# A change to a kernel

A Trainium2 kernel in Tile. Each change is traced through the code before it is run; then its result is given, and at the end why.

## The inputs

From the reference program:

~~~python
D_MODEL = 2048
BATCH = 1
SEQ = 256
DEPTH = 1
N_META = 16
BLOCK = 128
PAD = BLOCK - N_META
EPS = 1e-6
MASK_VALUE = -1e30
FOX_HEADS = 8
FOX_HEAD_DIM = D_MODEL // 16
FOX_WIDTH = FOX_HEADS * FOX_HEAD_DIM
GLA_HEADS = 4
GLA_KEY_WIDTH = D_MODEL // 2
GLA_VAL_WIDTH = D_MODEL
GLA_DK = GLA_KEY_WIDTH // GLA_HEADS
GLA_DV = GLA_VAL_WIDTH // GLA_HEADS
GLA_RANK = 16
GLA_TAU = 16.0
GLA_CHUNK = 64
D_FF = 4 * D_MODEL
SPLITS = (FOX_WIDTH, FOX_WIDTH, FOX_WIDTH, FOX_HEADS,
          GLA_KEY_WIDTH, GLA_KEY_WIDTH, GLA_VAL_WIDTH, GLA_VAL_WIDTH, GLA_RANK,
          D_MODEL, D_MODEL)
D_IN_PROJ = 3 * FOX_WIDTH + FOX_HEADS + 2 * GLA_KEY_WIDTH + 2 * GLA_VAL_WIDTH + GLA_RANK + 2 * D_MODEL
kernel_name = "fox_gla_gated_hybrid_block"
_drawn_inputs = setup_inputs
def setup_inputs(seed: int = 0) -> dict:
    key = jax.random.key(seed)
    ks = jax.random.split(key, 16)
    nrm = lambda k, shape, fan_in: jax.random.normal(k, shape, jnp.float32) * (fan_in ** -0.5)
    gain = lambda k, shape: 1.0 + 0.02 * jax.random.normal(k, shape, jnp.float32)
    return {
        "x": jax.random.normal(ks[0], (BATCH, SEQ, D_MODEL), jnp.float32),
        "meta_tokens": jax.random.normal(ks[1], (N_META, D_MODEL), jnp.float32),
        "norm_mix_g": gain(ks[2], (DEPTH, D_MODEL)),
        "w_in": nrm(ks[3], (DEPTH, D_MODEL, D_IN_PROJ), D_MODEL),
        "b_forget": jax.random.uniform(ks[4], (DEPTH, FOX_HEADS), jnp.float32, 1.0, 5.0),
        "w_alpha2": nrm(ks[5], (DEPTH, GLA_RANK, GLA_KEY_WIDTH), GLA_RANK),
        "b_alpha": 0.01 * jax.random.normal(ks[6], (DEPTH, GLA_KEY_WIDTH), jnp.float32),
        "gla_norm_g": gain(ks[7], (DEPTH, GLA_VAL_WIDTH)),
        "w_o_fox": nrm(ks[8], (DEPTH, FOX_WIDTH, D_MODEL), FOX_WIDTH),
        "w_o_gla": nrm(ks[9], (DEPTH, GLA_VAL_WIDTH, D_MODEL), GLA_VAL_WIDTH),
        "w_out": nrm(ks[10], (DEPTH, D_MODEL, D_MODEL), D_MODEL),
        "norm_mlp_g": gain(ks[11], (DEPTH, D_MODEL)),
        "w_ff1": nrm(ks[12], (DEPTH, D_MODEL, D_FF), D_MODEL),
        "w_ff2": nrm(ks[13], (DEPTH, D_FF, D_MODEL), D_FF),
        "final_norm_g": gain(ks[14], (D_MODEL,)),
    }
def setup_inputs(seed=0):
    import zlib
    import numpy as np
    out = dict(_drawn_inputs(seed))
    spreads = {}
    factors = {'norm_mix_g': 3.667,
     'b_alpha': 8.0,
     'gla_norm_g': 8.0,
     'norm_mlp_g': 11.643,
     'final_norm_g': 7.759}
    for name, (base, spread) in spreads.items():
        noise = np.random.default_rng([zlib.crc32(name.encode()), seed]).standard_normal(out[name].shape)
        drawn = base * np.exp(spread * noise) if base else spread * noise
        out[name] = __import__('jax').numpy.asarray(drawn.astype(out[name].dtype))
    for name, factor in factors.items():
        out[name] = (out[name] * factor).astype(out[name].dtype)
    return out
~~~

## The kernel

This version passes the check below. Parts that the changes do not touch are left out, as marked.

~~~python
from contextlib import ExitStack, nullcontext
import concourse.bass as bass
import concourse.tile as tile
from concourse import mybir
from concourse._compat import with_exitstack
F32 = mybir.dt.float32
F32R = mybir.dt.float32r
BF16 = mybir.dt.bfloat16
I32 = mybir.dt.int32
AF = mybir.ActivationFunctionType
ALU = mybir.AluOpType
AX = mybir.AxisListType
PSUM = bass.MemoryType.PSUM
P = 128
D = 2048
KT = D // P
NM = 16
NT = 256
NA = NM + NT
EPS = 1e-6
FOX_H, FOX_D = 8, 128
GLA_H, GLA_DK, GLA_DV = 4, 256, 512
C = 64
K0 = NM + C
D_FF = 8192
NG = 4
MASKED = -1e30
BIG = 3.0e38
# ... lines 29 to 34 stand in the diff
O_GA, O_GF, O_GG = 9224, 9240, 11288
def stream():
    s = []
    for h in range(GLA_H):
        gates = [("in", O_GR + 512 * h + 128 * i, 0) for i in range(4)]
        keys = [("in", O_GK + 256 * h + 128 * i, 0) for i in range(2)]
        queries = [("in", O_GQ + 256 * h + 128 * i, 0) for i in range(2)]
        s += gates + queries + keys if h == 0 else keys + queries
        s += [("in", O_GV + 512 * h + 128 * i, 0) for i in range(4)]
        if h > 0:
            s += gates
    for h in range(FOX_H):
# ... lines 47 to 55 stand in the diff
        s += [("fox", 128 * j, 0)]
        s += [("gla", 128 * j, 0), ("gla", 128 * (j + 1), 0)]
    s += [("out", 128 * j, 0) for j in range(KT)]
    for g in range(NG):
        s += [("ff1", 2048 * g + 128 * j, 0) for j in range(KT)]
# ... lines 61 to 63 left out
def trunk(ctx: ExitStack, tc: tile.TileContext, hT, w_small, w_all, consts, w_alpha2, out):
    nc = tc.nc
    serial = [0]
    def nm(s):
        serial[0] += 1
        return f"{s}_{serial[0]}"
    const = ctx.enter_context(tc.tile_pool(name="const", bufs=1))
    keep = ctx.enter_context(tc.tile_pool(name="keep", bufs=1))
    wp = ctx.enter_context(tc.tile_pool(name="wp", bufs=5))
    tmp = ctx.enter_context(tc.tile_pool(name="tmp", bufs=2))
    dram = ctx.enter_context(tc.tile_pool(name="dram", bufs=1, space=bass.MemoryType.DRAM))
    pg = ctx.enter_context(tc.tile_pool(name="pg", bufs=3, space=PSUM))
    px = ctx.enter_context(tc.tile_pool(name="px", bufs=5, space=PSUM))
    cum = ExitStack()
    lin = cum.enter_context(tc.tile_pool(name="lin", bufs=1))
    def bank(pool, s):
        return pool.tile([P, 512], F32, tag="bank", name=nm(s))
    waiting = []
    def later(n, fn):
        waiting.append([n, fn])
    def issued():
        for e in list(waiting):
            e[0] -= 1
            if e[0] <= 0:
                waiting.remove(e)
                e[1]()
# ... lines 90 to 92 left out
    chunk = [0]
    HK = KT // 2
    def pair(meta=False, low=False):
        n = HK * P
        w = wp.tile([P, 2 * n + 64], F32R, tag="w", name=nm("w"))
        a, b = (0, 20) if meta else (56, 56) if low else (24, 24)
        return [w[:, at : at + n].rearrange("p (k m) -> p k m", m=P) for at in (a, n + b)]
    def weight_half(c, i, hi=None, meta=False, low=False):
        raw = wp.tile([P, HK * P], F32, tag="raw", name=nm("raw"), bufs=RAW)
        upper, lo = pair(meta, low)
        if hi is None:
            hi = upper
        def step(k0, n):
            k = slice(k0, k0 + n)
            cols = slice(k0 * P, (k0 + n) * P)
            nc.sync.dma_start(raw[:, cols], w_all[c][:, i * HK * P + cols.start : i * HK * P + cols.stop])
            r = raw.rearrange("p (k m) -> p k m", m=P)[:, k, :]
            copied = nc.scalar.copy(hi[:, k, :], r).ins
            nc.vector.tensor_tensor(lo[:, k, :], r, hi[:, k, :].bitcast(F32), op=ALU.subtract)
            return copied
        return hi, lo, step
    def next_weights(keep_hi=None, meta=False, low=False):
# ... lines 115 to 117 left out
        for i in range(2):
            hi, lo, step = weight_half(c, i, None if keep_hi is None else keep_hi[:, HK * i : HK * (i + 1), :], meta, low)
            copied = step(0, HK)
# ... lines 121 to 123 left out
    behind = []
    def made(copied, units=2):
        for e in list(behind):
            e[0] -= units
            if e[0] <= 0:
                behind.remove(e)
                with tc.issue_after(copied):
                    e[1]()
    def wide_weights(c0, q, low=False, pairs=False):
        k0 = 4 * q
        parts = []
        for i in range(2):
            raw = wp.tile([P, HK * P], F32, tag="raw", name=nm("raw"), bufs=RAW)
            hi, lo = (t.rearrange("p k m -> p (k m)").rearrange("p (k c m) -> p k c m", k=2, m=P) for t in pair(low=low))
            r = raw.rearrange("p (c k m) -> p c k m", k=2, m=P)
            cols = slice((k0 + 2 * i) * P, (k0 + 2 * i + 2) * P)
# ... lines 140 to 146 left out
            copied = nc.scalar.copy(hi, r).ins
# ... lines 148 to 151 left out
    def steps(ap):
        return ap.rearrange("p (i a e) -> p a i e", a=4, e=4)
# ... lines 154 to 156 left out
        nc.tensor.matmul(steps(ps), hi, steps(row(x)), start=first, stop=False)
# ... lines 158 to 165 left out
    def gemm2(w, x, k0=0, nk=KT, pool=None, last=None):
        ps = bank(pool or pg, "ps")
        for k in range(nk):
            hi, lo = w(k0 + k)
            if last is None or k < nk - 1:
                mac2(ps, hi, lo, x[:, k], k == 0, k == nk - 1)
            else:
                nc.tensor.matmul(steps(ps), hi, steps(row(x[:, k])), start=False, stop=False)
                nc.tensor.matmul(steps(ps[:, 0:NT]), lo, steps(last), start=False, stop=True)
        issued()
        return ps
    def token_rows(x, n, between=None, nk=KT, **kw):
        pts = [[bank(px, "pt") for _ in range(2)] for _ in range(n)]
        for i, q in [(i, q) for i in range(n) for q in range(nk // 4 - 1)] + [(i, nk // 4 - 1) for i in range(n)]:
            w = wide_weights(chunk[0] + 4 * i, q, **kw)
            for k in range(4 * q, 4 * q + 4):
                hi, lo = w(k)
                for t, ps in enumerate(pts[i]):
                    xh, xl = (x[:, k, o, P * t : P * t + P] for o in range(2))
                    nc.tensor.matmul(steps(ps), xh, steps(hi), start=(k == 0), stop=False)
                    nc.tensor.matmul(steps(ps), xh, steps(lo), start=False, stop=False)
                    nc.tensor.matmul(steps(ps), xl, steps(hi), start=False, stop=(k == nk - 1))
                if between and k == 9:
                    between()
        chunk[0] += 4 * n * nk // KT
        issued()
# ... lines 192 to 204 stand in the diff
                                    both[32 * c : 32 * c + 32, 0:n].rearrange("s (i e) -> s i e", i=4))
# ... lines 206 to 213 stand in the diff
                      for o in range(2))
            split_to(hi, lo, back[:, :, t])
    def gemm_all(w):
        ps = bank(pg, "psa")
        for k in range(KT):
# ... lines 219 to 221 left out
        issued()
        return ps
    def join(ps):
        b = tmp.tile([P, NM], F32, tag="join", name=nm("join"))
        nc.scalar.copy(b, ps[:, NA : NA + NM])
        nc.vector.tensor_tensor(ps[:, 0:NM], ps[:, 0:NM], b, op=ALU.add)
    def total(ps, t=None):
        b = tmp.tile([P, NT], F32, tag="evb", name=nm("evb"), bufs=1)
        nc.scalar.copy(b, ps[:, NT:512])
        if t is None:
            t = tmp.tile([P, NT], F32, tag="evt", name=nm("evt"), bufs=4)
        nc.vector.tensor_tensor(t, ps[:, 0:NT], b, op=ALU.add)
        return t
    def split_to(dst_hi, dst_lo, src):
        nc.scalar.copy(dst_hi, src)
        nc.vector.tensor_tensor(dst_lo, src, dst_hi.bitcast(F32), op=ALU.subtract)
    def split(pool, tag, src, bufs=None):
        kw = {} if bufs is None else {"bufs": bufs}
        hi = pool.tile(list(src.shape), F32R, tag=tag + "h", name=nm(tag + "h"), **kw)
        lo = pool.tile(list(src.shape), F32R, tag=tag + "l", name=nm(tag + "l"), **kw)
# ... lines 242 to 251 left out
    def halves(n):
        return [scratch[0].tile([P, NA], F32R, tag=t, name=nm(t), bufs=1)[:, 0:n] for t in ("csh", "csl")]
    def root_of_sums(y, ps, part, v, scale):
        hi, lo = halves(y.shape[-1])
        split_to(hi, lo, part)
# ... lines 257 to 259 left out
    def root(y, ps, v, r, scale):
        nc.vector.tensor_scalar(v, ps, scale, EPS, op0=ALU.mult, op1=ALU.add)
        nc.vector.tensor_scalar(r.bitcast(I32), v.bitcast(I32), 1, None, op0=ALU.logical_shift_right)
        nc.vector.tensor_scalar(y.bitcast(I32), r.bitcast(I32), -1.0, 1597463007.0, op0=ALU.mult, op1=ALU.add)
        for _ in range(3):
            nc.vector.tensor_tensor(r, y, y, op=ALU.mult)
            nc.vector.scalar_tensor_tensor(r, r, -0.5, v, op0=ALU.mult, op1=ALU.mult)
            nc.vector.scalar_tensor_tensor(y, r, 1.5, y, op0=ALU.add, op1=ALU.mult)
# ... lines 268 to 274 stand in the diff
    x_hi, x_lo = x_row[:, :, 0:NA], x_row[:, :, NA:]
    x = x_row[:, :, NM : NM + 2 * NT].rearrange("p k (o t) -> p k o t", t=NT)
    X_LO = slice(NM, NM + NA)
    cons = const.tile([P, 425], F32, name="cons")
    ident, scan = cons[:, 0:P], cons[:, P : P + NA]
    ggn, ba, bf = cons[:, 400:416], cons[:, 416:424], cons[:, 424:425]
    room = keep.tile([P, KT * 2 * NT + 64], F32, tag="s2", name="room")
    at_room = [0]
    def take(*shape):
        n = 1
        for d in shape:
            n *= d
        ap = room[:, at_room[0] : at_room[0] + n]
        at_room[0] += n
        if len(shape) == 2:
            ap = ap.rearrange("p (a b) -> p a b", b=shape[1])
# ... lines 291 to 298 stand in the diff
    sqs = [take(4, NA) for _ in range(2)]
    acc = take(4, NA)
    meta = take(KT, NM)
    def first_weights(c0, n, k0):
        raw = wp.tile([P, HK * P], F32, tag="raw", name=nm("raw"), bufs=RAW)
        hi, lo = pair()
        r, hi, lo = (t[:, 0 : 2 * n * P].rearrange("p (c k m) -> p c k m", k=2, m=P)
                     for t in (raw, hi.rearrange("p k m -> p (k m)"), lo.rearrange("p k m -> p (k m)")))
        def load(c, m):
            return nc.sync.dma_start(r[:, c : c + m], w_all[c0 + c : c0 + c + m, :, k0 * P : (k0 + 2) * P].rearrange(
                "c p (k m) -> p c k m", m=P))
        def cut(c, m, ks=slice(0, 2)):
            cs = slice(c, c + m)
            i = nc.scalar.copy(hi[:, cs, ks], r[:, cs, ks])
            nc.vector.tensor_tensor(lo[:, cs, ks], r[:, cs, ks], hi[:, cs, ks].bitcast(F32), op=ALU.subtract)
            return i.ins
        return hi, lo, load, cut
    def load_h(eng, k0, n):
        eng.dma_start(h[:, k0 : k0 + n, :], hT[:, k0 : k0 + n, :])
    def square(q):
        sq = acc if q == 0 else sqs[q % 2]
        nc.scalar.activation(sq, h[:, 4 * q : 4 * q + 4, 0:NA], AF.Square)
        if q:
            nc.vector.tensor_tensor(acc, acc, sq, op=ALU.add)
    stages = {}
    def load_stage(s, part):
        c0, n = ((0, 4), (4, 3))[part]
# ... lines 326 to 333 left out
    for cols in (NT, NT, NT, NT):
# ... lines 335 to 339 left out
    for s in range(KT // 2):
# ... lines 341 to 345 left out
        for kk in range(2):
# ... lines 347 to 355 left out
            elif kk == 0:
                for w, n in ((wa, 4), (wb, 3)):
                    copied = w[3](0, n)
        if s == 0:
            wa[3](2, 2)
            for kk in range(2):
                copied = wb[3](0, 3, slice(kk, kk + 1))
        at = [(w[0][:, c], w[1][:, c]) for w, n in ((wa, 4), (wb, 3)) for c in range(n)]
# ... lines 364 to 372 left out
        if s < KT // 2 - 1:
            groups = [range(4), range(4, NF)] if s else [range(2), range(2, 4), range(4, NF)]
            order = [(c, 2 * s + kk, part) for g in groups for kk in range(2) for part in range(2) for c in g]
        else:
            order = [(c, 2 * s + kk, part) for c in range(NF) for kk in range(2) for part in range(2)]
# ... lines 378 to 382 left out
    chunk[0] = NF
# ... lines 384 to 405 left out
    both = take(NA)
# ... lines 407 to 436 left out
        nc.vector.tensor_tensor(four, four, half.unsqueeze(3).to_broadcast([P, 2, 4, C]), op=ALU.subtract)
# ... lines 438 to 460 left out
    def gla_gates(ts):
        sg = att.tile([P, 4, NT], F32, tag="sg", name=nm("sg"))
# ... lines 463 to 468 left out
    def padded(pool, name, cols, dtype=F32):
# ... lines 470 to 473 left out
    NB = NA - 4 * C
# ... lines 475 to 479 left out
    own = lin.tile([C, 4, NB], F32, name="own")
    nc.gpsimd.memset(own, 1.0)
    nc.gpsimd.affine_select(own, own, pattern=[[-NB, 4], [0, NB]], compare_op=ALU.is_ge, fill=0.0, base=0,
                            channel_multiplier=1)
    nc.gpsimd.affine_select(own, own, pattern=[[NB, 4], [1, NB]], compare_op=ALU.is_ge, fill=0.0, base=0,
                            channel_multiplier=-1)
    def gla_head(hd, sg, ready=None):
# ... lines 487 to 543 left out
        def turn(i, vT):
            if not pv:
                pv.extend(bank(px, s) for s in ("p0", "p1"))
            cols = slice(P * i, P * (i + 1))
            nc.tensor.transpose(pv[0][:, cols], vT[:, 0:P], ident)
            nc.tensor.transpose(pv[1][:, cols], vT[:, P : 2 * P], ident)
            if i == 3:
                p2 = bank(px, "p2")[:, 0:P]
                nc.tensor.transpose(p2, vg, ident)
                split_to(*v0, pv[0])
                nc.scalar.copy(v1, pv[1])
                nc.scalar.copy(vz, p2)
# ... lines 556 to 587 left out
        def sums():
# ... lines 589 to 594 left out
                nc.vector.tensor_tensor(oT[:, i, :], oT[:, i, :], st["sg"][:, i, :], op=ALU.mult)
# ... lines 596 to 598 left out
        if sg is None:
            sg = gla_gates(None)
# ... lines 601 to 605 left out
    att = cum.enter_context(tc.tile_pool(name="att", bufs=1, reuse_waits="tile"))
# ... lines 607 to 611 left out
    ps = bank(pg, "psa")
# ... lines 613 to 638 left out
    og = og_tile()
    cum.close()
    branches = ExitStack()
    late = branches.enter_context(tc.tile_pool(name="late", bufs=1, reuse_waits="tile"))
    of = operand(late, "of", FOX_H, at=24)
    fox = ExitStack()
    att = fox.enter_context(tc.tile_pool(name="fox", bufs=2, reuse_waits="tile"))
# ... lines 646 to 657 left out
    def fox_head(hd):
        fk = att.tile([P, NA], F32, tag="fk", name=nm("fk"))
        fq = att.tile([P, NT], F32, tag="fq", name=nm("fq"))
        ps = gemm_all(next_weights(meta=True))
# ... lines 662 to 669 left out
        for dst, src in ((nc0[:, NM:], negc[:, hd, NM : NM + P]), (negc[:, hd, NM + P :],) * 2):
# ... lines 671 to 690 left out
        ps = gemm_all(next_weights(meta=True))
# ... lines 692 to 709 left out
        def turn_p():
            pt = bank(px, "pt")
# ... lines 712 to 719 left out
        def out_v():
# ... lines 721 to 723 left out
            nc.scalar.copy(of[:, hd, 0, :], po[:, 0:NT])
            nc.vector.tensor_tensor(of[:, hd, 1, :], po[:, 0:NT], of[:, hd, 0, :].bitcast(F32),
                                    op=ALU.subtract)
            nc.scalar.copy(og4[:, four], corners(po[:, 0:NT]))
        def out_corners():
            pu = bank(px, "pu")
# ... lines 730 to 732 left out
            nc.scalar.copy(vz, pu[:, 0:P])
            nc.vector.tensor_tensor(pz.rearrange("p (b q) -> p b q", q=NM), same,
                                    pu[:, 2 * P - NM : 2 * P].unsqueeze(1).to_broadcast([P, NC, NM]), op=ALU.mult)
            later(1, lambda: fill_corners(pu, vz, pz))
        def fill_corners(pu, vz, pz):
            nc.tensor.matmul(pu[:, 2 * P : 3 * P], vz, pz, start=True, stop=True)
            nc.vector.tensor_tensor(og4, og4, pu[:, 2 * P : 3 * P].rearrange("p (h c q) -> p h c q", c=2, q=NM),
                                    op=ALU.add)
            hi, lo = (of[:, hd - 3 : hd + 1, o, :].rearrange("p h (c q) -> p h c q", q=P)[:, :, :, P - NM :]
                      for o in range(2))
            split_to(hi, lo, og4)
        later(2, turn_v)
        later(2, turn_p)
        later(3, out_v)
        if four == 3:
# ... lines 748 to 753 stand in the diff
        s = late.tile([P, NT], F32, tag="gate", name=nm("gate"), bufs=5)
        nc.scalar.activation(s, t, AF.Sigmoid)
# ... lines 756 to 807 stand in the diff
            nc.scalar.activation(acc, ht[:, j, :], AF.Square)
        else:
            sq = gat.tile([P, NT], F32, tag="hsq", name=nm("hsq"))
            nc.scalar.activation(sq, ht[:, j, :], AF.Square)
            nc.gpsimd.tensor_tensor(acc, acc, sq, op=ALU.add)
    def add_residual(j, ps):
        b = tmp.tile([P, NT], F32, tag="evb", name=nm("evb"), bufs=1)
        nc.scalar.copy(b, ps[:, NT:512])
        nc.vector.tensor_tensor(ht[:, j, :], ps[:, 0:NT], ht[:, j, :], op=ALU.add)
        nc.vector.tensor_tensor(ht[:, j, :], ht[:, j, :], b, op=ALU.add)
    fast = ExitStack()
# ... lines 819 to 927 stand in the diff
            a_box[g] = operand(keep, "a", at=48, tag="s1")
        return a_box[g]
# ... lines 930 to 940 stand in the diff
    for j in range(KT):
        add_residual(j, gemm2(next_weights(), y))
        nc.scalar.activation(x2[:, j, 0, :], ht[:, j, :], AF.Identity, scale=gain(1, j))
        nc.vector.scalar_tensor_tensor(x2[:, j, 1, :], ht[:, j, :], gain(1, j),
                                       x2[:, j, 0, :].bitcast(F32), op0=ALU.mult, op1=ALU.subtract)
        square_sum(j, acc2)
        if j < 4:
            nc.vector.tensor_scalar(gained[:, NT * j : NT * (j + 1)], ht[:, j, :], gain(1, j), None, op0=ALU.mult)
        if j == 3:
# ... lines 950 to 958 stand in the diff
                    run()
# ... lines 960 to 966 stand in the diff
    parts = ones_tile[:, PARTS_AT : PARTS_AT + 2 * NT]
    unit = ones_tile[:, PARTS_AT + 1024 + 16 : PARTS_AT + 1024 + 16 + 2 * NT]
    nc.gpsimd.memset(unit.bitcast(F32), 1.0)
    def norm2():
        hi, lo = parts[:, 0:NT], parts[:, NT:]
        split_to(hi, lo, acc2)
        v = gat.tile([P, 2], F32, name="r2v", bufs=1)
        ps = bank(px, "pn")
        for t in range(2):
            for n, part in enumerate((hi, lo)):
                nc.tensor.matmul(steps(ps[:, NT * t : NT * t + NT]), part[:, P * t : P * t + P], steps(unit[:, 0:NT]),
                                 start=(t == 0 and n == 0), stop=(t == 1 and n == 1), skip_group_check=True)
        nc.vector.tensor_copy(v, ps[:, 0 : 2 * NT : NT])
# ... lines 980 to 987 stand in the diff
        s = gat.tile([P, NT], F32, tag="hsq", name=nm("asq"))
        nc.vector.tensor_tensor(s, t, t, op=ALU.mult)
        split_to(a[:, f, 0, :], a[:, f, 1, :], s)
    def hidden(a, b, pt, slots, summed=False):
        both = turn_tile()
        u = both[:, 4 * NT :].rearrange("p (t f) -> p t f", t=2)
        def part(t):
            nc.scalar.activation(u[:, t, :], pt[t], AF.Relu, scale=r2[:, t : t + 1])
            nc.scalar.activation(u[:, t, :], u[:, t, :], AF.Square)
            return cells(u[:, t, :])
        def ready(back):
            turned_parts(a, b, back)
            if summed:
                token_sums(s_a, lambda i, t: back[:, 2 * i : 2 * i + 2, t], both[:, 0 : 8 * P])
        turn([lambda t=t: part(t) for t in range(2)], ready, both, slots=slots)
    def gathered(g, b, pt):
        js = slice(4 * b, 4 * b + 4)
        rs = [ht[:, js, P * t : P * t + P] for t in range(2)]
        for r, ps in zip(rs, pt):
            if g == 0:
                nc.scalar.copy(r, cells(ps))
            else:
                nc.vector.tensor_tensor(r, cells(ps), r, op=ALU.add)
        if g < NG - 2:
            return
        def add(back):
            for t in range(2):
                r = ht[:, js, P * t : P * t + P].rearrange("p j (c r) -> p j c r", r=32)
                nc.gpsimd.tensor_tensor(r, r, back[:, :, t], op=ALU.add)
        def reload():
            nc.scalar.dma_start(ht[:, js, :], kept[:, 4 * b * NT : 4 * (b + 1) * NT].rearrange("p (j t) -> p j t", t=NT))
        turn([lambda r=r: r for r in rs], add, turn_tile(), slots=(8, 11, 14), reload=reload)
    def normed(j):
        square_sum(j, acc)
        nc.scalar.activation(ht[:, j, :], ht[:, j, :], AF.Identity, scale=gain(2, j))
        if j == 0:
            tc.keep_in_program_order(nc.scalar.preload_act_table_set("natural_log_exp_and_others"))
    acc = gat.tile([P, NT], F32, tag="acc", name="acc3", bufs=1)
    index = 0
# ... lines 1027 to 1033 stand in the diff
            run()
            if index == 0 and i == 2:
                norm2()
            if i in at and steps_next:
                steps_next[at.index(i)]()
        if index == 1:
            spread()
# ... lines 1041 to 1046 stand in the diff
    for f in range(12, KT):
        relu2(a, f, gemm2(next_weights(low=True), x2))
    for j in range(KT - NL):
        add_residual(j, gemm2(next_weights(low=True), a))
        normed(j)
    whi = keep.tile([P, 8 + NL * KT * P + 56], F32R, tag="s2", name="whi_last")[:, 40 : 40 + NL * KT * P].rearrange(
        "p (n k m) -> p n k m", k=KT, m=P)
    ends = []
    def lower(n):
        j, ps = KT - NL + n, bank(pg if n < 2 else px, "ps")
        w = next_weights(whi[:, n], low=True)
        for k in range(KT):
            nc.tensor.matmul(steps(ps[:, 0:NT]), w(k)[1], steps(a[:, k, 0, :]), start=(k == 0), stop=(k == KT - 1))
        ends.append((j, w, ps))
    def half(t0, between, within=None):
        tok = slice(t0, t0 + P)
# ... lines 1063 to 1091 left out
    def row(i, sqs):
        tok = slice(P * i, P * (i + 1))
        sums = pn[i][:, 0:P]
# ... lines 1095 to 1098 left out
        nc.scalar.activation(y, sums, AF.Ln, scale=1.0 / D, bias=eps)
# ... lines 1100 to 1137 left out
def kernel(**inputs):
# ... lines 1139 to 1151 left out
    blocks = stream()
    w_all = np.empty((len(blocks), P, D), f32)
    for i, (name, c, r) in enumerate(blocks):
        m = mats[name]
        dst = w_all[i].reshape(P, KT, P)
# ... lines 1157 to 1164 left out
    hT = np.concatenate([a["meta_tokens"], a["x"][0]], axis=0).T
    gains = np.stack([a["norm_mix_g"][0], a["norm_mlp_g"][0], a["final_norm_g"]], axis=1)
# ... lines 1167 to 1189 left out
~~~

## The check

Each version is built for the chip and then run in the instruction-level simulator with its race detector on. The run must end, and the outputs must be finite and agree with the reference within bounds. A version can fail by a data race, a semaphore race, a deadlock, NaN or inf, wrong values, a read of memory that it has not written, or a refusal by the build. The simulator fills memory that was never written with NaN and refuses most reads of bytes that still belong to an earlier tile. Tile gives a tile its slot at its first write; tiles of one tag take their slots in the order in which the code first writes them, while other ready work may be reordered; a deadlock over slots is found when the kernel is built. The race detector takes semaphore waits and drains, with what follows from them, as order. Queue order serves between TensorE's matmuls and transposes, except in the row-tile case below; on another engine it does not order a compute instruction's write after an earlier compute instruction's read, whatever the distance. It also counts as data races, when nothing orders them, two engines on one PSUM bank and 32-partition quadrant, reads included; two matmuls from different row tiles of one tiling mode into one bank and quadrant; and two Pool instructions in which different Q7 cores both read or both write the same 16 partitions, the cores being counted from each operand's start partition. A wait on an engine's compute instruction covers its earlier compute instructions. Most reads of SBUF or PSUM bytes last written under another tensor's name are refused, padding included.

## Change 1, to the kernel above

~~~diff
--- before.py
+++ after.py
@@ -29,6 +29,7 @@
 RAW = 5
 NL = 4
 SUMS_AT = 32
+SX_AT = 0
 PARTS_AT = 56
 O_FQ, O_FK, O_FV, O_FF = 0, 1024, 2048, 3072
 O_GQ, O_GK, O_GV, O_GR = 3080, 4104, 5128, 7176
@@ -47,9 +48,9 @@
         s += [("in", o + 128 * h, 0) for o in (O_FK, O_FQ, O_FV)]
     s += [("in", o + 128 * j, 0) for j in (12, 13, 14) for o in (O_GF, O_GG)][0:5]
     for b in range(3):
-        s += [("in", o + 128 * j, 0) for o in (O_GF, O_GG) for j in range(4 * b, 4 * b + 4)]
+        s += [("gla", 128 * j, 0) for j in range(4 * b, 4 * b + 4)]
+        s += [("in", o + 128 * j, 0) for o in (O_GG, O_GF) for j in range(4 * b, 4 * b + 4)]
         s += [("fox", 128 * j, 0) for j in range(4 * b, 4 * b + 4, 2)]
-        s += [("gla", 128 * j, 0) for j in range(4 * b, 4 * b + 4)]
     for j in (12, 14):
         if j == 14:
             s += [("in", o, 0) for o in (O_GG + 128 * 14, O_GF + 128 * 15, O_GG + 128 * 15)]
@@ -192,13 +193,12 @@
         return pts
     def cells(ap):
         return ap.rearrange("p (j m) -> p j m", m=P)
-    def turn(rows, then, both, into=None, slots=(10, 12, 14), reload=None):
+    def turn(rows, then, both, far=None, slots=(10, 12, 14), reload=None):
         n = 4 * NT
         for t, r in enumerate(rows):
             nc.vector.transpose(both[:, 0:n].rearrange("p (i t j r) -> p t i j r", i=4, t=2, r=32)[:, t],
                                 r().rearrange("p j (i s) -> p i j s", i=4, s=32))
-        back = both[:, n:] if into is None else into
-        there = dram.tile([P, n], F32, tag="there", name=nm("there"), bufs=2)
+        there = far or dram.tile([P, n], F32, tag="there", name=nm("there"), bufs=2)
         def away():
             for c in range(4):
                 nc.scalar.dma_start(there.rearrange("(i s) (c e) -> c s i e", i=4, c=4)[c],
@@ -206,8 +206,12 @@
         behind.append([slots[0], away])
         if reload:
             behind.append([slots[0], reload])
-        behind.append([slots[1], lambda: nc.scalar.dma_start(back, there)])
-        behind.append([slots[2], lambda: then(back.rearrange("p (c t j r) -> p j t c r", c=4, t=2, r=32))])
+        if far is None:
+            back = both[:, n:]
+            behind.append([slots[1], lambda: nc.scalar.dma_start(back, there)])
+            behind.append([slots[2], lambda: then(returned(back))])
+    def returned(back):
+        return back.rearrange("p (c t j r) -> p j t c r", c=4, t=2, r=32)
     def turned_parts(dst, b, back):
         for t in range(2):
             hi, lo = (dst[:, 4 * b : 4 * b + 4, o, P * t : P * t + P].rearrange("p j (c r) -> p j c r", r=32)
@@ -268,7 +272,7 @@
     def operand(pool, name, nk=KT, at=0, **kw):
         t = pool.tile([P, at + nk * 2 * NT], F32R, name=nm(name), **kw)
         return t[:, at:].rearrange("p (k o t) -> p k o t", o=2, t=NT)
-    h = keep.tile([P, KT, NA + 3], F32, name="h")
+    h = keep.tile([P, KT, NA + 3], F32, tag="h", name="h")
     ROW = 576
     x_row = keep.tile([P, 0 + KT * ROW + 24], F32R, tag="s1", name="x")[:, 0 : 0 + KT * ROW].rearrange(
         "p (k r) -> p k r", r=ROW)[:, :, 0 : 2 * NA]
@@ -291,8 +295,9 @@
         return ap
     wsm = take(KT, 40)
     wa2 = take(1024)
+    residual = [h]
     def gain(i, k):
-        return h[:, k, NA + i : NA + i + 1]
+        return residual[0][:, k, NA + i : NA + i + 1]
     NF = 7
     warm = bank(px, "warm")
     first_ps = [bank(pg if c < 3 else px, "ps") for c in range(NF)]
@@ -748,6 +753,15 @@
             later(3, out_corners)
     for hd in range(FOX_H):
         fox_head(hd)
+    def token_sums(dst, src, temp):
+        v = temp.rearrange("p (s k m) -> p s k m", s=4, m=P)
+        c, d = (v[:, i].rearrange("p k (c r) -> p k c r", r=32) for i in (0, 1))
+        s3, s4 = (v[:, i].rearrange("p k (c r) -> p k c r", r=32) for i in (2, 3))
+        nc.vector.tensor_tensor(c, src(0, 1), src(1, 1), op=ALU.add)
+        nc.vector.tensor_tensor(s3, src(0, 0), src(0, 1), op=ALU.subtract)
+        nc.vector.tensor_tensor(d, c, src(0, 0), op=ALU.subtract)
+        nc.vector.tensor_tensor(s4, src(1, 0), d, op=ALU.subtract)
+        split_to(dst[:, :, :, 0, :], dst[:, :, :, 1, :], v)
     def gate(**kw):
         t = total(gemm2(next_weights(), x, **kw))
         nc.gpsimd.tensor_tensor(t, t, rbt, op=ALU.mult)
@@ -756,52 +770,206 @@
         return s
     x_end = late.tile([P, NT + 64], F32R, name="x_end")[:, 32 : 32 + NT]
     nc.scalar.copy(x_end, x[:, KT - 1, 0, :])
-    r1 = late.tile([P, 2], F32, name="r1")
+    r1_row = late.tile([P, 6], F32, name="r1")
+    r1 = r1_row[:, 0:2]
     line1 = dram.tile([1, NT], F32, name="line1")
     for t in range(2):
         nc.sync.dma_start(line1[:, P * t : P * t + P], rbt[0:1, P * t : P * t + P])
         nc.sync.dma_start(r1[:, t : t + 1], line1[:, P * t : P * t + P].rearrange("o p -> p o"))
+    s_x = keep.tile([P, 16 * P + 64], F32R, tag="h", name="s_x")[:, SX_AT : SX_AT + 16 * P].rearrange(
+        "p (s k o m) -> p s k o m", k=2, o=2, m=P)
+    gains = r1_row[:, 2:6].unsqueeze(2)
+    v4, v4s = (wp.tile([P, HK * P], F32, tag="raw", name=nm("raw"), bufs=RAW) for _ in range(2))
+    v4 = v4.rearrange("p (k m) -> p k m", k=4)
+    nc.sync.dma_start(v4, hT[:, 0:4, NM:NA])
+    nc.sync.dma_start(gains, hT[:, 0:4, NA : NA + 1])
+    nc.vector.tensor_tensor(v4, v4, gains.to_broadcast([P, 4, NT]), op=ALU.mult)
+    v4 = v4.rearrange("p k (t c r) -> p k t c r", t=2, r=32)
+    token_sums(s_x, lambda i, t: v4[:, 2 * i : 2 * i + 2, t], v4s)
     ahead = [gate(last=x_end if i == 4 else None) for i in range(5)]
     flush()
     fox.close()
     mix = ExitStack()
     mp = mix.enter_context(tc.tile_pool(name="mix", bufs=1, reuse_waits="tile"))
-    yf = mp.tile([P, KT, NT], F32, name="yf")
-    turned = []
-    def columns(b):
-        s = [mp.tile([P, 2, 512], F32, tag="s" + g, name=nm("s" + g)) for g in "fg"]
-        for u in s:
-            for t, ps in enumerate(token_rows(x, 1, low=True)[0]):
+    yf = mp.tile([P, 4, NT], F32, name="yf")
+    def fetched(c0, k0, hold=None, pairs=False):
+        if hold:
+            raw = hold_pool[0].tile([P, HK * P], F32, tag=hold, name=nm(hold))
+        else:
+            raw = wp.tile([P, HK * P], F32, tag="raw", name=nm("raw"), bufs=RAW)
+        cols = slice(k0 * P, (k0 + 2) * P)
+        if pairs:
+            for c in range(2):
+                nc.sync.dma_start(raw[:, HK * P // 2 * c : HK * P // 2 * (c + 1)].rearrange("p (h e) -> p h e", h=2),
+                                  w_all[c0 + c].rearrange("p (h e) -> p h e", h=2)[:, :, cols])
+            return raw
+        nc.sync.dma_start(raw.rearrange("p (c k m) -> p c k m", k=2, m=P),
+                          w_all[c0 : c0 + 4, :, cols].rearrange("c p (k m) -> p c k m", m=P))
+        return raw
+    def cut(raw, low=False):
+        hi, lo = (t.rearrange("p k m -> p (k m)").rearrange("p (k c m) -> p k c m", k=2, m=P) for t in pair(low=low))
+        r = raw.rearrange("p (c k m) -> p k c m", k=2, m=P)
+        copied = nc.scalar.copy(hi, r).ins
+        nc.vector.tensor_tensor(lo, r, hi.bitcast(F32), op=ALU.subtract)
+        made(copied, 1)
+        return [t.rearrange("p k c m -> p k (c m)") for t in (hi, lo)]
+    def less(dst, a, b):
+        nc.vector.tensor_tensor(dst, a, b, op=ALU.subtract)
+    hold_pool = [None]
+    def product_into(ps, xs, w, start=False):
+        for k in range(2):
+            hi, lo = w[0][:, k, :], w[1][:, k, :]
+            xh, xl = xs(k, 0), xs(k, 1)
+            for i, (l, r) in enumerate(((xh, hi), (xh, lo), (xl, hi))):
+                nc.tensor.matmul(steps(ps), l, steps(r), start=start and k == 0 and i == 0, stop=False,
+                                 skip_group_check=True)
+    def tokens(x, t, k0):
+        return lambda k, o: x[:, k0 + k, o, P * t : P * t + P]
+    def pair_of(f1, x, sums, evict, even, by_rows=False, low=False):
+        f2 = f1 + 4
+        pools = dict(x=px, v=px, y=px, z=px) if even else dict(x=pg, v=pg, y=pg, z=px)
+        banks, got = {}, {}
+        def bk(n):
+            if n not in banks:
+                banks[n] = bank(pools[n], "b" + n)
+            return banks[n]
+        def product(n, xs, w, start=False):
+            product_into(bk(n), xs, w, start)
+        def own(t, k0):
+            return tokens(x, t, k0)
+        def split_of(raw):
+            return cut(raw, low)
+        def summed(i):
+            return lambda k, o: sums[:, i, k, o, :]
+        def plain(f, k0):
+            w = split_of(fetched((f1, f2)[f], k0))
+            for t in (0, 1):
+                product("yxzv"[2 * f + t], own(t, k0), w)
+        def held():
+            got["b"], got["c"] = fetched(f2, 0, "hb"), fetched(f2, 2, "hc")
+        def step1():
+            r11 = fetched(f1, 0)
+            w = split_of(r11)
+            got["a"] = hold_pool[0].tile([P, HK * P], F32, tag="ha", name=nm("ha"))
+            less(got["a"], got["b"], r11)
+            product("x", own(0, 0), w, True)
+            nc.scalar.copy(bk("y"), bk("x"))
+        def step2():
+            w = split_of(got["a"])
+            less(got["a"], got["c"], got["a"])
+            product("v", summed(0), w, True)
+            less(got["b"], got["c"], got["b"])
+            got["m5"] = hold_pool[0].tile([P, 512], F32, tag="m5", name=nm("m5"))
+            nc.scalar.copy(got["m5"], bk("v"))
+        def step3():
+            got["21"] = fetched(f1, 2)
+            product("x", summed(1), split_of(got["a"]))
+            nc.vector.tensor_tensor(bk("z"), bk("x"), got["m5"], op=ALU.add)
+        def step4():
+            less(got["a"], got["21"], got["a"])
+            product("y", own(0, 2), split_of(got["21"]))
+        def step5():
+            product("x", summed(2), split_of(got["b"]))
+            nc.vector.tensor_tensor(bk("v"), bk("x"), got["m5"], op=ALU.add)
+        def step6():
+            product("z", summed(3), split_of(got["c"]))
+        def step7():
+            product("x", own(1, 2), split_of(got["a"]))
+        def out(f):
+            evict(f, [bk(n) for n in ("yx", "zv")[f]])
+        if by_rows:
+            order = [(f, k) for k0 in (4, 8) for f in (0, 1) for k in (k0, k0 + 2)]
+            order += [(0, 12), (0, 14), (1, 12), (1, 14)]
+        else:
+            order = [(f, k) for f in (0, 1) for k in range(4, KT, 2)]
+        def rest(f, k0):
+            plain(f, k0)
+            if k0 == KT - 2:
+                out(f)
+        return [held, step1, step2, step3, step4, step5, step6, step7], [lambda e=e: rest(*e) for e in order]
+    A0 = chunk[0]
+    def columns():
+        hold_pool[0] = mp
+        waiting_rows, far, made_s = {}, [], {}
+        def lone(b, which, k0):
+            key = (which, b)
+            if k0 == 0:
+                waiting_rows[key] = [bank(pg, which) for _ in range(2)]
+            src, c0 = (og, A0 + 14 * b) if which == "gla" else (of, A0 + 14 * b + 12)
+            w = cut(fetched(c0, k0, pairs=which == "fox"), True)
+            for t, ps in enumerate(waiting_rows[key]):
+                product_into(ps, tokens(src, t, k0), w, k0 == 0)
+            if which == "fox" and k0 == 6:
+                joined(b)
+        def gated(b, f, pt):
+            g = "gf"[f]
+            u = made_s[b, g] = mp.tile([P, 2, 512], F32, tag="s" + g, name=nm("s" + g))
+            for t, ps in enumerate(pt):
                 nc.scalar.activation(u[:, t, :], ps, AF.Sigmoid, scale=r1[:, t : t + 1])
-        for u, src, nk in ((s[0], of, 8), (s[1], og, KT)):
-            for t, ps in enumerate(token_rows(src, 1, nk=nk, low=True, pairs=nk < KT)[0]):
-                nc.vector.tensor_tensor(u[:, t, :], ps, u[:, t, :], op=ALU.mult)
-        for t in range(2):
-            nc.vector.tensor_tensor(s[0][:, t, :], s[0][:, t, :], s[1][:, t, :], op=ALU.add)
-        turn([lambda t=t: cells(s[0][:, t, :]) for t in range(2)], lambda back: turned.append((b, back)),
-             s[1].rearrange("p t f -> p (t f)"), yf[:, 4 * b : 4 * b + 4].rearrange("p j t -> p (j t)"))
-    for b in range(3):
-        columns(b)
+            if g == "g":
+                for t, ps in enumerate(waiting_rows["gla", b]):
+                    nc.vector.tensor_tensor(u[:, t, :], ps, u[:, t, :], op=ALU.mult)
+        def joined(b):
+            sf, sg = made_s[b, "f"], made_s[b, "g"]
+            for t, ps in enumerate(waiting_rows["fox", b]):
+                nc.vector.tensor_tensor(sf[:, t, :], ps, sf[:, t, :], op=ALU.mult)
+            for t in range(2):
+                nc.vector.tensor_tensor(sf[:, t, :], sf[:, t, :], sg[:, t, :], op=ALU.add)
+            far.append(dram.tile([P, 4 * NT], F32, tag="far", name=nm("far"), bufs=3))
+            turn([lambda t=t: cells(sf[:, t, :]) for t in range(2)], None, sg.rearrange("p t f -> p (t f)"),
+                 far=far[b], slots=(8,))
+        made_pairs = [pair_of(A0 + 14 * b + 4, x, s_x, lambda f, pt, b=b: gated(b, f, pt), True, low=True)
+                      for b in range(3)]
+        work = []
+        for b in range(3):
+            work += [lambda b=b, k=k: lone(b, "gla", k) for k in range(0, KT, 2)]
+            work += made_pairs[b][1]
+            work += [lambda b=b, k=k: lone(b, "fox", k) for k in range(0, KT // 2, 2)]
+        at = {}
+        for n, i in enumerate((-1, 0, 2, 3, 4, 5, 6, 7)):
+            at.setdefault(i, []).append(made_pairs[0][0][n])
+        for b in (1, 2):
+            for n, i in enumerate((-3, -2, 0, 2, 3, 4, 6, 7)):
+                at.setdefault(24 * b + i, []).append(made_pairs[b][0][n])
+        for run in at[-1]:
+            run()
+        for i, run in enumerate(work):
+            run()
+            for step in at.get(i, []):
+                step()
+            issued()
+        chunk[0] += 42
+        backs = [mp.tile([P, 4 * NT], F32, tag=t, name=nm("back")) for t in ("ha", "hb", "hc")]
+        for b in (0, 1):
+            nc.scalar.dma_start(backs[b], far[b])
+        behind.append([11, lambda: nc.scalar.dma_start(backs[2], far[2])])
+        return backs
+    backs = columns()
+    residual[0] = keep.tile([P, KT, NA + 3], F32, tag="h", name="h2")
+    def reload_h(k0):
+        nc.sync.dma_start(residual[0][:, k0 : k0 + 4, :], hT[:, k0 : k0 + 4, :])
     for j0 in (12, 14):
         gates = ahead[0:4] if j0 == 12 else [ahead[4]] + [gate() for _ in range(3)]
         w = next_weights()
+        reload_h(j0 - 12)
+        reload_h(j0 - 4)
         for j in range(2):
             t = total(gemm2(w, of, k0=8 * j, nk=8))
             nc.vector.tensor_tensor(gates[2 * j], gates[2 * j], t, op=ALU.mult)
         for j in range(2):
             t = total(gemm2(next_weights(), og))
             nc.vector.tensor_tensor(t, gates[2 * j + 1], t, op=ALU.mult)
-            nc.vector.tensor_tensor(yf[:, j0 + j, :], gates[2 * j], t, op=ALU.add)
+            nc.vector.tensor_tensor(yf[:, j0 - 12 + j, :], gates[2 * j], t, op=ALU.add)
     y = operand(keep, "y", at=16, tag="s1")
-    for b, back in turned:
-        turned_parts(y, b, back)
+    for b, back in enumerate(backs):
+        turned_parts(y, b, returned(back))
     for j in range(12, KT):
-        split_to(y[:, j, 0, :], y[:, j, 1, :], yf[:, j, :])
+        split_to(y[:, j, 0, :], y[:, j, 1, :], yf[:, j - 12, :])
     mix.close()
     branches.close()
     gat = ctx.enter_context(tc.tile_pool(name="gat", bufs=2, reuse_waits="tile"))
     scratch[0] = gat
-    ht = h[:, :, NM:NA]
+    ht = residual[0][:, :, NM:NA]
     x2 = operand(keep, "x2", at=24, tag="s2")
     def square_sum(j, acc):
         if j == 0:
@@ -819,109 +987,12 @@
     fp = fast.enter_context(tc.tile_pool(name="fast", bufs=1, reuse_waits="tile"))
     def turn_tile():
         return gat.tile([P, KT * P], F32, tag="o", name=nm("turn"))
-    def token_sums(dst, src, temp):
-        v = temp.rearrange("p (s k m) -> p s k m", s=4, m=P)
-        c, d = (v[:, i].rearrange("p k (c r) -> p k c r", r=32) for i in (0, 1))
-        s3, s4 = (v[:, i].rearrange("p k (c r) -> p k c r", r=32) for i in (2, 3))
-        nc.vector.tensor_tensor(c, src(0, 1), src(1, 1), op=ALU.add)
-        nc.vector.tensor_tensor(s3, src(0, 0), src(0, 1), op=ALU.subtract)
-        nc.vector.tensor_tensor(d, c, src(0, 0), op=ALU.subtract)
-        nc.vector.tensor_tensor(s4, src(1, 0), d, op=ALU.subtract)
-        split_to(dst[:, :, :, 0, :], dst[:, :, :, 1, :], v)
     def sums_tile(name):
         t = fp.tile([P, 16 * P + 64], F32R, name=name)
         return t[:, SUMS_AT : SUMS_AT + 16 * P].rearrange("p (s k o m) -> p s k o m", k=2, o=2, m=P)
     s_x2, s_a = sums_tile("s_x2"), sums_tile("s_a")
     gained = turn_tile()
     kept = dram.tile([P, KT * NT], F32, name="kept")
-    def fetched(c0, k0, hold=None):
-        if hold:
-            raw = fp.tile([P, HK * P], F32, tag=hold, name=nm(hold))
-        else:
-            raw = wp.tile([P, HK * P], F32, tag="raw", name=nm("raw"), bufs=RAW)
-        nc.sync.dma_start(raw.rearrange("p (c k m) -> p c k m", k=2, m=P),
-                          w_all[c0 : c0 + 4, :, k0 * P : (k0 + 2) * P].rearrange("c p (k m) -> p c k m", m=P))
-        return raw
-    def cut(raw):
-        hi, lo = (t.rearrange("p k m -> p (k m)").rearrange("p (k c m) -> p k c m", k=2, m=P) for t in pair())
-        r = raw.rearrange("p (c k m) -> p k c m", k=2, m=P)
-        copied = nc.scalar.copy(hi, r).ins
-        nc.vector.tensor_tensor(lo, r, hi.bitcast(F32), op=ALU.subtract)
-        made(copied, 1)
-        return [t.rearrange("p k c m -> p k (c m)") for t in (hi, lo)]
-    def less(dst, a, b):
-        nc.vector.tensor_tensor(dst, a, b, op=ALU.subtract)
-    pair_count = [0]
-    def pair_of(x, sums, evict, by_rows=False):
-        f1 = chunk[0]
-        f2 = f1 + 4
-        chunk[0] += 8
-        even = pair_count[0] % 2 == 0
-        pair_count[0] += 1
-        pools = dict(x=px, v=px, y=px, z=px) if even else dict(x=pg, v=pg, y=pg, z=px)
-        banks, got = {}, {}
-        def bk(n):
-            if n not in banks:
-                banks[n] = bank(pools[n], "b" + n)
-            return banks[n]
-        def product(n, xs, w, start=False):
-            ps = bk(n)
-            for k in range(2):
-                hi, lo = w[0][:, k, :], w[1][:, k, :]
-                xh, xl = xs(k, 0), xs(k, 1)
-                for i, (l, r) in enumerate(((xh, hi), (xh, lo), (xl, hi))):
-                    nc.tensor.matmul(steps(ps), l, steps(r), start=start and k == 0 and i == 0, stop=False,
-                                     skip_group_check=True)
-        def own(t, k0):
-            return lambda k, o: x[:, k0 + k, o, P * t : P * t + P]
-        def summed(i):
-            return lambda k, o: sums[:, i, k, o, :]
-        def plain(f, k0):
-            w = cut(fetched((f1, f2)[f], k0))
-            for t in (0, 1):
-                product("yxzv"[2 * f + t], own(t, k0), w)
-        def held():
-            got["b"], got["c"] = fetched(f2, 0, "hb"), fetched(f2, 2, "hc")
-        def step1():
-            r11 = fetched(f1, 0)
-            w = cut(r11)
-            got["a"] = fp.tile([P, HK * P], F32, tag="ha", name=nm("ha"))
-            less(got["a"], got["b"], r11)
-            product("x", own(0, 0), w, True)
-            nc.scalar.copy(bk("y"), bk("x"))
-        def step2():
-            w = cut(got["a"])
-            less(got["a"], got["c"], got["a"])
-            product("v", summed(0), w, True)
-            less(got["b"], got["c"], got["b"])
-            got["m5"] = fp.tile([P, 512], F32, tag="m5", name=nm("m5"))
-            nc.scalar.copy(got["m5"], bk("v"))
-        def step3():
-            got["21"] = fetched(f1, 2)
-            product("x", summed(1), cut(got["a"]))
-            nc.vector.tensor_tensor(bk("z"), bk("x"), got["m5"], op=ALU.add)
-        def step4():
-            less(got["a"], got["21"], got["a"])
-            product("y", own(0, 2), cut(got["21"]))
-        def step5():
-            product("x", summed(2), cut(got["b"]))
-            nc.vector.tensor_tensor(bk("v"), bk("x"), got["m5"], op=ALU.add)
-        def step6():
-            product("z", summed(3), cut(got["c"]))
-        def step7():
-            product("x", own(1, 2), cut(got["a"]))
-        def out(f):
-            evict(f, [bk(n) for n in ("yx", "zv")[f]])
-        if by_rows:
-            order = [(f, k) for k0 in (4, 8) for f in (0, 1) for k in (k0, k0 + 2)]
-            order += [(0, 12), (0, 14), (1, 12), (1, 14)]
-        else:
-            order = [(f, k) for f in (0, 1) for k in range(4, KT, 2)]
-        def rest(f, k0):
-            plain(f, k0)
-            if k0 == KT - 2:
-                out(f)
-        return [held, step1, step2, step3, step4, step5, step6, step7], [lambda e=e: rest(*e) for e in order]
     a_box = {}
     def operand_a(g):
         if g not in a_box:
@@ -930,11 +1001,16 @@
     def pairs():
         for g in range(NG):
             for p in range(1 if g == NG - 1 else 2):
-                yield (g, p), lambda: pair_of(x2, s_x2, lambda f, pt, g=g, p=p: hidden(
+                yield (g, p), lambda: pair_of(blocks(), x2, s_x2, lambda f, pt, g=g, p=p: hidden(
                     operand_a(g), 2 * p + f, pt, (7, 10, 13) if (g, f) == (NG - 1, 1) else (8, 11, 14),
-                    g < NG - 1 and p + f == 0))
+                    g < NG - 1 and p + f == 0), p == 0)
             for p in range(0 if g == NG - 1 else 2):
-                yield None, lambda: pair_of(operand_a(g), s_a, lambda f, pt, g=g, p=p: gathered(g, 2 * p + f, pt), p == 0)
+                yield None, lambda: pair_of(blocks(), operand_a(g), s_a, lambda f, pt, g=g, p=p: gathered(g, 2 * p + f, pt), p == 0, p == 0)
+    hold_pool[0] = fp
+    ff = [chunk[0] + KT]
+    def blocks():
+        ff[0] += 8
+        return ff[0] - 8
     coming = pairs()
     first_pair = next(coming)
     acc2 = gat.tile([P, NT], F32, tag="acc", name="acc2", bufs=1)
@@ -950,9 +1026,7 @@
             g4 = gained[:, 0 : 4 * NT].rearrange("p (j t c r) -> p j t c r", j=4, t=2, r=32)
             token_sums(s_x2, lambda i, t: g4[:, 2 * i : 2 * i + 2, t], gained[:, 4 * NT :])
         if j == 3:
-            c, chunk[0] = chunk[0], chunk[0] + KT - 1 - j
             steps_now, rest_now = first_pair[1]()
-            chunk[0] = c
         if j in (3, 5, 8, 11):
             for step in {3: slice(0, 1), 5: slice(1, 3), 8: slice(3, 5), 11: slice(5, 7)}[j], :
                 for run in steps_now[step]:
@@ -960,7 +1034,6 @@
         if j % 4 == 3:
             nc.scalar.dma_start(kept[:, NT * (j - 3) : NT * (j + 1)].rearrange("p (j t) -> p j t", t=NT),
                                 ht[:, j - 3 : j + 1, :])
-    chunk[0] += 8
     r2 = gat.tile([P, 2], F32, name="r2", bufs=1)
     r2b = keep.tile([P, NT], F32, tag="rb", name="r2b")
     ones_tile = turn_tile().bitcast(F32R)
@@ -980,8 +1053,8 @@
         root(r2, v, v, gat.tile([P, 2], F32, name="r2r", bufs=1), 1.0 / D)
     def spread():
         line = dram.tile([1, NT], F32, name="line")
-        nc.sync.dma_start(line.rearrange("o (t p) -> p (o t)", t=2), r2)
-        nc.sync.dma_start(r2b, line.to_broadcast([P, NT]))
+        nc.gpsimd.dma_start(line.rearrange("o (t p) -> p (o t)", t=2), r2)
+        nc.gpsimd.dma_start(r2b, line.to_broadcast([P, NT]))
     def relu2(a, f, ps):
         t = total(ps)
         nc.vector.scalar_tensor_tensor(t, t, 0.0, r2b, op0=ALU.max, op1=ALU.mult)
@@ -1027,7 +1100,7 @@
     while rest_now:
         key, make = next(coming, (None, None))
         steps_next, rest_next = make() if make else ([], [])
-        at = (0, 1, 2, 3, 4, 5, 7, 9) if index % 4 == 2 else (0, 2, 3, 4, 5, 7, 9, 10)
+        at = {1: (0, 3, 4, 5, 6, 8, 9, 10), 2: (0, 1, 2, 3, 4, 5, 7, 9)}.get(index % 4, (0, 2, 3, 4, 5, 7, 9, 10))
         if index == 0:
             steps_now[7]()
         for i, run in enumerate(rest_now):
@@ -1041,6 +1114,7 @@
         issued()
         rest_now, index = rest_next, index + 1
     a = operand_a(NG - 1)
+    chunk[0] = ff[0]
     fast.close()
     tail = ctx.enter_context(tc.tile_pool(name="tail", bufs=2, reuse_waits="tile"))
     hidden(a, 2, *token_rows(x2, 1), slots=(5, 8, 10))
~~~

### Trace

1. The diff, hunk by hunk.
   - Constants: `SX_AT = 0`.
   - `stream()`: per `b` the order becomes 4 gla, 4 GG, 4 GF, 2 fox.
   - `turn`: `into` goes, `far` comes (a DRAM tile). With `far` there is no return trip. `returned` is new.
   - `h` gets tag "h" in `keep`; `gain` reads `residual[0]`.
   - `token_sums` moves up. `r1_row` is [P, 6]. `s_x` is written under tag "h" from `hT`, using two `raw` tiles.
   - `yf` shrinks to [P, 4, NT]. `fetched`, `cut`, `less` and `pair_of` move up. `columns()` runs three pairs in `px`, with lone products in `pg`.
   - `h2` (tag "h") is refilled by `reload_h` in the `j0` loop; `ht` is now a view of `h2`.
   - MLP: `blocks()` hands out chunk indices, and `chunk[0] = ff[0]` follows at the end.
   - `spread` moves to gpsimd, and `at` changes for `index % 4 == 1`.

2. Do the weight indices match the stream? After `ahead` takes five blocks, `A0` points at the first gla block. For b=0: gla A0..A0+3, GG +4..+7, GF +8..+11, fox +12, +13, so 14 in all. `lone` uses `A0 + 14 * b` and `A0 + 14 * b + 12`, and `pair_of` uses `A0 + 14 * b + 4` with `f2 = f1 + 4`. Three rounds make 42, which equals `chunk[0] += 42`. `"gf"[f]` names f=0 "g" (GG), which multiplies gla; f=1 (GF) multiplies fox in `joined`. This agrees.

3. Is the fox fetch laid out as `cut` reads it? Each half of raw, 512 wide, is `p (h e)` with h=2 and e=256, from the source `(h e)` with h=2, e=1024, columns `k0 * P` to `(k0 + 2) * P`. Column block 2c+h therefore sits at (2c+h)*256, as `"p (c k m) -> p k c m"` expects.

4. Are `s_x` and its sources sound? `v4` is 4*256 = 1024 columns, exactly HK*P. It is written by the DMA from `hT[:, 0:4, NM:NA]`, scaled by `gains` loaded from `hT[:, 0:4, NA : NA + 1]` as [P,4,1]. `v4s` is fully written by the four DVE ops (c, s3, d, s4 are the four slices) before `split_to` reads it. `s_x` needs 2112 words; `h` has 16*275 = 4400. The slot passes from `h` to `s_x` at the first write, after the readers of `h`.

5. The hold tiles and step timing. For b=0 `held` runs first, then the steps after work items 0, 2, 3, 4, 5, 6, 7, and `plain` starts at item 8. For b=1 `held` follows item 21 and step1 item 22. The prior pair evicts x and y at item 13, z and v at item 19. Four banks of five in `px` suffice. In `pg`, gla holds two banks until item 13, and fox takes two at items 20 to 23. No slot cycle appears.

6. The y and z banks of the first pair are seeded by `nc.scalar.copy(bk("y"), bk("x"))` and a DVE add, then receive matmuls without a start. The Trainium skill (PSUM page) says such a matmul overwrites where the written-bit is clear, and that engine writes do not set bits. Formerly full-width `token_rows` banks came before in `px`; now banks of the fox heads do, and `fill_corners` for one starts a group on 128 columns only, which clears the bits of its whole bank. Which bank y and z inherit depends on slot order and on the left-out lines of `turn_p` and `out_v`. This is a possible wrong-value fault, not a settled one.

7. The transfers of `joined`. After b=2 (item 71), `away` waits 8 units and the load of `backs[2]` waits 11. Nine `next_weights` follow in the `j0` loop (3, then 3 gates + 3). Whether each counts 2 units in `made` stands in left-out lines; with `units=2` they give 18, so both run before `turned_parts`. `away` of b=0 and b=1 runs 8 cuts later, while `sg` is next written only at item 13 of the next round. `backs` reuse ha, hb, hc at the same 1024 words, after all reads of the old tiles.

8. `yf`: the write is `yf[:, j0 - 12 + j, :]` with j0=12, 14 and j=0, 1, giving 0, 1, 2, 3. The read is `yf[:, j - 12, :]` for j=12..15, giving 0..3. All four are written before they are read.

9. Who writes `h2`? `residual[0] = keep.tile([P, KT, NA + 3], F32, tag="h", name="h2")` is a new tile, with nothing in it under its name. Its loads are `reload_h(j0 - 12)` and `reload_h(j0 - 4)`, each filling `k0 : k0 + 4`, inside `for j0 in (12, 14)`.
   - j0 = 12: k0 = 0 fills rows 0..3; k0 = 8 fills rows 8..11.
   - j0 = 14: k0 = 2 fills rows 2..5; k0 = 10 fills rows 10..13.
   The union is 0..5 and 8..13. Rows 6, 7, 14 and 15 are not loaded. Full coverage would need starts 0, 4, 8 and 12, and a step of two in `j0` cannot give those from these offsets.

10. Does another line fill rows 6, 7, 14 or 15 before they are read? Between the tile and its use the code is printed: `ht = residual[0][:, :, NM:NA]`, the pools, `x2`, `square_sum`. None writes `h2`. `load_h` writes the old `h`, a different tile. `reload` in `gathered` fills `ht[:, js, :]` from `kept`, but that comes after the MLP begins, and `kept` is itself stored from `ht`.

11. The first read: in `for j in range(KT)`, `add_residual(j, gemm2(next_weights(), y))` runs `nc.vector.tensor_tensor(ht[:, j, :], ps[:, 0:NT], ht[:, j, :], op=ALU.add)`. Trips 0..5 find loaded rows. Trip 6 reads `ht[:, 6, :]`, words 6*275+16 to 6*275+272, that is 1666 to 1921 of the slot. Those bytes were last written under `s_x` where it reached (its 2048 data columns from `SX_AT` cover them). `gain(1, 6)` at word 1923 is in the same state. Row 7 straddles 1925 to 2199, partly `s_x` and partly the old `h`; rows 14 and 15 still hold old `h` bytes. Each is a read of bytes belonging to an earlier tile, which the simulator refuses even where the old `h` held the same numbers.

12. The rest. `chunk[0]` before the `KT` loop points at the out blocks, so `ff = [chunk[0] + KT]` is the first ff block, as the removed offset gave at j=3. `blocks()` is called only when a pair is made, in order. `spread` on gpsimd writes `line` and reads it back, both tracked by Tile. No further fault is needed from these.

13. Ranking. Step 9 holds on every schedule, since the missing rows do not depend on timing, and it stops the run at trip 6 of the residual loop. The PSUM bit question in step 6 would show only as wrong numbers in the comparison at the end, which the run would not reach. The forecast is a refused read of another tile's bytes in `h2`.

Verdict before the run: it reads memory that it has not written, or goes out of bounds (chance of passing: 2 in 100).

### Result

The version read memory that it had not written, or went out of bounds.

~~~text
RuntimeError: Attempt to read data for sbuf tensor h2_7390 (id: 865) accessed memory that's potentially conflicting with
  - s_x_5526 (line 779, id: 630)
~~~

## Trying a fix

Steps 9 to 11 found it: `h2_7390` (id 865) is the tile named "h2", and `s_x_5526` (line 779, id 630) is its predecessor under tag "h", met at row 6. The repair must supply the starts 0, 4, 8 and 12.

~~~diff
--- before.py
+++ after.py
@@ -952,6 +952,6 @@
         gates = ahead[0:4] if j0 == 12 else [ahead[4]] + [gate() for _ in range(3)]
         w = next_weights()
-        reload_h(j0 - 12)
-        reload_h(j0 - 4)
+        reload_h(2 * (j0 - 12))
+        reload_h(2 * (j0 - 12) + 8)
         for j in range(2):
             t = total(gemm2(w, of, k0=8 * j, nk=8))
~~~

Trip 12 now loads rows 0 to 3 and 8 to 11, and trip 14 loads 4 to 7 and 12 to 15, so all sixteen rows are written once before the residual loop. Four DMAs remain and no space is added. The main risk is the one of step 6: wrong values from the first pair's seeded `y` and `z` banks, which the refusal hid. It depends on banks inherited through left-out lines, so it lowers the chance noticeably. Chance of passing: 72 in 100.

The patched version gave wrong values.

~~~text
output 0 (1, 256, 2048): relative error 9.368e-02 (under 2e-2 is asked for); farthest at (0, 32, 538): 2.0578556060791016 for -3.4238288402557373
~~~

### A second try, on top of the first

The refusal of `h2` is gone; a fault that it hid now shows: output 0 has relative error 9.368e-02 where 2e-2 is asked for, farthest at token 32. The likely source is step 6. `step1` seeds `y` by a ScalarE copy and `step3` seeds `z` by a DVE add; their matmuls all lack a start. The Trainium skill (PSUM page) says such writes leave the written-bits alone, so clear bits turn the first addition into an overwrite and the seed is lost. `fill_corners` leaves a bank with only 128 columns set. Both banks carry tokens 0 to 127, where token 32 lies. Bank `v` is safe: `step2` starts it full width. This repair is to set all 512 columns' bits in the very tiles seeded, before the seed. Priming the pool beforehand would rest on slot order.

~~~diff
--- before.py
+++ after.py
@@ -838,4 +838,7 @@
         def own(t, k0):
             return tokens(x, t, k0)
+        def marked(n, w):
+            nc.tensor.matmul(steps(bk(n)), own(0, 0)(0, 0), steps(w[0][:, 0, :]), start=True, stop=False,
+                             skip_group_check=True)
         def split_of(raw):
             return cut(raw, low)
@@ -854,4 +857,5 @@
             less(got["a"], got["b"], r11)
             product("x", own(0, 0), w, True)
+            marked("y", w)
             nc.scalar.copy(bk("y"), bk("x"))
         def step2():
@@ -864,5 +868,7 @@
         def step3():
             got["21"] = fetched(f1, 2)
-            product("x", summed(1), split_of(got["a"]))
+            w = split_of(got["a"])
+            product("x", summed(1), w)
+            marked("z", w)
             nc.vector.tensor_tensor(bk("z"), bk("x"), got["m5"], op=ALU.add)
         def step4():
~~~

`marked` writes 128 partitions by 512 columns with a start, so every bit of the bank is set; the seed then replaces its data, and later matmuls add onto it. The order of first writes stays `x`, `y`, `v`, `z`, and no tile or bank is added. Tile orders the matmul before the seed on the same bank. The remaining risk is that the wrong values have another source, in left-out lines, since the inherited bits were not seen. Chance of passing: 84 in 100.

The patched version passed the check.

The run confirms that the reload starts and the two `marked` calls together pass the check; the patched version was not run on a chip. This cures both faults. Which seeded bank had clear bits, and which pairs need `marked`, no run isolates; the second cause guessed the inherited bits from left-out lines. The price is two extra matmuls in each pair, MLP pairs included. "Met at row 6" is inferred; the message gives no row.

## Why change 1 failed

The deciding rule of the first fault, from the check as described, is that most reads of bytes last written under another tensor's name are refused. Before the change `h` stayed in its slot and served as the residual, so no reload from `hT` had to be complete.

The second rule is the written-bit rule of the Trainium skill (PSUM page), recounted in step 6. Before the change the `px` banks of `token_rows` came first, and their matmuls with a start were full width. `marked` sets the bits in the seeded tile itself, whatever it inherits.

A chip would be harmed by both (not run). Row 6 and part of row 7 would take `s_x` values in place of the input; rows 14 and 15 would likely still hold the same numbers from the old `h`. Where a seeded bank's bits are clear, the seed is lost without an error.

The trace in hindsight. Step 9 decided the first fault and step 11 placed the read. The starts 0, 8, 2, 10, the words 1666 to 1921, word 1923 and the item numbers 13, 19, 21 to 23 all recount.

Step 6's doubt was well founded: with the reload mended the outputs were wrong, and with the bits of `y` and `z` set first the patched version passed. Step 13's expectation that this fault would show only in the final comparison held too. Which banks were inherited still rests on left-out lines. Step 7 rested on left-out calls of `made`; the passing run bears out its conclusion, though not the count of units.

To carry over. When a persistent tile is released and later reloaded piecemeal under a new name, list the rows each reload call covers over every loop trip, and compare the union with the rows read afterwards. When a PSUM bank is seeded by another engine and then accumulated, make sure that its written-bits are set wherever the matmuls must add. A matmul with a start over every partition and column used, into that very tile before the seed, does so whatever the bank held before; bits left by an earlier tile serve only where they are known to be set on every column used. A seed of 0 is right either way.
